# A change to a kernel

A Trainium2 kernel in raw Bass. Each change is traced through the code before it is run; then its result is given, and at the end why.

## The inputs

From the reference program:

~~~python
D_MODEL = 1024
BATCH = 1
SEQ = 256
DEPTH = 4
N_MIXERS = 3
EXPAND = 2
D_INNER = EXPAND * D_MODEL
CONF_KERNEL = 31
SHORT_KERNEL = 3
FOX_HEADS = 16
FOX_HEAD_DIM = D_INNER // FOX_HEADS
Q_BLOCK = 128
NORM_EPS = 1e-6
N_A = (DEPTH + 2) // 3
N_B = (DEPTH + 1) // 3
N_C = DEPTH // 3
DEPTH_2 = 1
HEAD_DIM = 64
REL_BUCKETS = 32
REL_MAX_DIST = 2048
A_HEADS = 8
A_IDX_HEADS = 4
A_IDX_DIM = 64
A_TOPK_MAX = 256
B_HEADS = 8
B_KV_HEADS = 2
B_GROUP = B_HEADS // B_KV_HEADS
B_CMP_LEN = 32
B_CMP_STRIDE = 16
B_SEL_LEN = 64
B_SEL_TOPK_MAX = 16
B_WINDOW = 512
B_Q_BLOCK = 64
C_GROUPS = ((128, 1), (512, 4), (2048, 16))
C_HEADS_PER_GROUP = 4
C_HEADS = C_HEADS_PER_GROUP * len(C_GROUPS)
C_PAD = 2048
REL_HEADS = A_HEADS + B_HEADS + C_HEADS
D_FF = ((8 * D_MODEL + 3 * 256 - 1) // (3 * 256)) * 256
IN_TOTAL = sum(IN_SIZES)
_gather_rows = jax.vmap(lambda a, i: a[i])
_drawn_inputs = setup_inputs
def setup_inputs(seed=0):
    out = dict(first_inputs(seed))
    for name, value in second_inputs(seed + 1).items():
        if name != "x":
            out[name + "_2"] = value
    return out
def setup_inputs(seed=0):
    import zlib
    import numpy as np
    out = dict(_drawn_inputs(seed))
    spreads = {}
    factors = {'a_conv_b': 3.17,
     'a_ln_b': 5.69,
     'b_q_norm': 3.242,
     'b_k_norm': 3.532,
     'qk_norm_g_2': 2.785}
    for name, (base, spread) in spreads.items():
        noise = np.random.default_rng([zlib.crc32(name.encode()), seed]).standard_normal(out[name].shape)
        drawn = base * np.exp(spread * noise) if base else spread * noise
        out[name] = jnp.asarray(drawn.astype(out[name].dtype))
    for name, factor in factors.items():
        out[name] = (out[name] * factor).astype(out[name].dtype)
    return out
~~~

## The kernel

This version passes the check below. Parts that the changes do not touch are left out, as marked.

~~~python
from contextlib import ExitStack
import numpy as np
import concourse.bass as bass
from concourse import mybir
F32 = mybir.dt.float32
F32R = mybir.dt.float32r
ALU = mybir.AluOpType
ACT = mybir.ActivationFunctionType
AX = mybir.AxisListType.X
P = 128
S = 256
TB = S // P
D = 1024
KD = D // P
E = 2048
# ... lines 16 to 18 left out
TAPS = 31
TAPS_DVE = 20
TAPS_POOL = TAPS - TAPS_DVE
# ... lines 22 to 27 left out
NCMP = (S - 32) // 16 + 1
# ... lines 29 to 61 left out
    for tb in range(TB):
# ... lines 63 to 66 left out
        for half in range(2):
# ... lines 68 to 78 left out
def program(nc, t, out):
    ctx = ExitStack()
    with ctx:
# ... lines 82 to 88 left out
        def sem(name):
            return ctx.enter_context(nc.semaphore(name))
        cst = sb("cst", C_END)
        ident = cst[:, C_ID:C_ID + P]
# ... lines 93 to 99 left out
        std = sb("std", 2 * S)
        rr = sb("rr", 2 * S)
# ... lines 102 to 129 left out
        convw = sb("convw", 2 * TAPS * KE)
# ... lines 131 to 148 left out
        Lb = scratch[:, 0:6 * 384].rearrange("p (r w) -> p r w", w=384)
        PT = scratch[:, 2304:2304 + 6 * 384].rearrange("p (r w) -> p r w", w=384)
        bank = [ctx.enter_context(nc.psum_tensor(f"bank{i}", [P, 512], F32)) for i in range(8)]
# ... lines 152 to 164 left out
        mstat = small[:, 64:64 + 18].rearrange("p (r n) -> p r n", r=3)
# ... lines 166 to 176 left out
        half_done = sem("half_done")
# ... lines 178 to 208 left out
        def wait(eng, s, value):
            if value > 0:
                eng.wait_ge(s, value)
# ... lines 212 to 216 left out
        def unit_in(w, segments, dve=False, plain=False):
            parts, at = [], 0
# ... lines 219 to 224 left out
        def unit_block(w, nk, c0, dve=True):
# ... lines 226 to 229 left out
        def unit_rows(w, k0, nk, c0, width, per, dve=True):
# ... lines 231 to 257 left out
        def hs(u):
            return range(first_half[u], first_half[u + 1] if u + 1 < len(first_half) else len(halves))
# ... lines 260 to 278 left out
        def split_ready(pe, h):
            pe.wait_ge(hi_done, n_hi[h])
            if halves[h][4]:
                pe.wait_ge(lo_dve, n_dve(h))
            else:
                pe.wait_ge(lo_pool, n_hi[h] - n_dve(h))
        hi_at, dve_at, pool_at = [0], [0], [0]
        def hi_to(act, h_last):
            while hi_at[0] <= min(h_last, len(halves) - 1):
                h = hi_at[0]
                hi_at[0] += 1
                if not is_split(h):
                    continue
                u, src, k, n, _ = halves[h]
                landed(act, u)
                q = n_hi[h] - 1
                if q >= HALVES:
                    act.wait_ge(half_done, splits[q - HALVES] + 1)
                nc.scalar.copy(piece(whi, h)[:, :, 0:n], src).then_inc(hi_done, 1)
# ... lines 298 to 306 left out
        def lo_dve_to(dve, h_last):
            lo_to(dve, nc.vector, dve_at, True, lo_dve, h_last)
        def lo_pool_to(pool, h_last):
            lo_to(pool, nc.gpsimd, pool_at, False, lo_pool, h_last)
        groups = []
# ... lines 312 to 352 left out
        def plan_fox(ph):
# ... lines 354 to 358 left out
            for s, (kind, i) in enumerate(FOX_PAIRS):
                c0 = (3 if kind == "z" else 2) * E + i * 4 * P
# ... lines 361 to 374 left out
        m_rb, m_n, m_mix = sem("m_rb"), sem("m_n"), sem("m_mix")
        m_hi, m_lo, m_ev = sem("m_hi"), sem("m_lo"), sem("m_ev")
        br_used, br_sum, mix_s, mixed = sem("br_used"), sem("br_sum"), sem("mix_s"), sem("mixed")
        oh_done, ol_done, mh_done, ml_done = sem("oh_done"), sem("ol_done"), sem("mh_done"), sem("ml_done")
# ... lines 379 to 582 left out
        def norm_dve_all(dve, ph, ks=range(KD)):
# ... lines 584 to 616 left out
        def proj_T(pe, g, u, first=False, ph=0, at=None, at_k=None, between=None):
# ... lines 618 to 643 left out
        def proj_wide(pe, m, u, first=False, ph=0):
# ... lines 645 to 670 left out
        def proj_N_split(pe, g, u):
            b = take_bank(pe, g)
            for a, h in enumerate(hs(u)):
                split_ready(pe, h)
                wh, wl = piece(whi, h), piece(wlo, h)
                for tb in range(TB):
                    o, ts = b[:, tb * S:(tb + 1) * S], slice(tb * P, (tb + 1) * P)
                    for k in range(4):
                        first, end = a == 0 and k == 0 and tb == 0, a == 1 and k == 3
# ... lines 680 to 688 left out
        def out_unit(pe, n, i, hi, lo, nk, ready, base):
# ... lines 690 to 704 left out
            for a, h in enumerate(hs(u)):
# ... lines 706 to 708 left out
                for k in range(KD):
# ... lines 710 to 712 left out
                    first, end = kk == 0 and a == 0, kk == nk - 1
# ... lines 714 to 717 left out
        def out_pe_ffn(pe, n):
            for d in range(2):
                for k0, u in n["out"][d]:
                    for i, h in enumerate(hs(u)):
                        split_ready(pe, h)
                        wh, wl = piece(whi, h), piece(wlo, h)
                        ks = range(k0 + 2 * i, k0 + 2 * i + 2)
# ... lines 725 to 728 left out
                        for tb in range(TB):
                            o, ts = bank[4 + 2 * d + tb][:, :], slice(tb * P, (tb + 1) * P)
# ... lines 731 to 739 left out
        def act_ahead(act, u):
            hi_to(act, ahead(u))
# ... lines 742 to 818 left out
        def conf_act(act, n):
# ... lines 820 to 846 left out
            for c in range(KE):
                act.wait_ge(u_done, j * KE + c + 1)
                for i in range(TAPS_POOL):
# ... lines 850 to 863 left out
                    bias = cols[:, ROWB + j * KE + c:ROWB + j * KE + c + 1] if i == 0 else 0.0
                    nc.scalar.activation(tmp[:, m % 4, :], src, ACT.Identity, scale=taps[:, j, k, c:c + 1],
                                         bias=bias).then_inc(tmp_done, 1)
# ... lines 867 to 900 left out
        def conf_pool(pool, n):
            j = n["j"]
            lo_pool_to(pool, last(n["vg"][0][1]))
            for c in range(KE):
                first = (j * KE + c) * TAPS_POOL
# ... lines 906 to 929 left out
        def conf_dve(dve, n):
# ... lines 931 to 967 left out
            for gi, cs in enumerate(TILE_GROUPS):
# ... lines 969 to 973 left out
                pair = len(cs) == 2
# ... lines 975 to 1020 left out
            nc.vector.scalar_tensor_tensor(l_var, l_sums[:, :, 1], 1.0 / E, l_msq, ALU.mult, ALU.subtract).then_inc(var_done, 1)
            def diagonal(i, col):
                for tb in range(TB):
                    nc.vector.tensor_scalar(l_diag[i][:, tb * P:(tb + 1) * P], ident, col[:, tb:tb + 1], None, ALU.mult).then_inc(stat_diag, 1)
# ... lines 1025 to 1030 left out
            def centre(q):
                nc.vector.tensor_tensor(yb[:, 2 * q:2 * q + 2, :], yb[:, 2 * q:2 * q + 2, :], both(3), ALU.add).then_inc(dc_done, 1)
# ... lines 1033 to 1037 left out
            for q in range(KE // 2 + 2):
                if q + 2 < KE // 2:
                    centre(q + 2)
                if q < KE // 2:
                    dve.wait_ge(dc_done, j * (KE // 2) + q + 1)
                    nc.vector.tensor_tensor(yb[:, 2 * q:2 * q + 2, :], yb[:, 2 * q:2 * q + 2, :], both(2), ALU.mult).then_inc(dn_done, 1)
# ... lines 1044 to 1050 left out
        def conf_pe(pe, n):
# ... lines 1052 to 1061 left out
            def stats_turned():
                pe.wait_ge(mean_done, j + 1)
                nc.tensor.transpose(bank[7][:, 0:P], x_sums[:, 0:P], ident)
                nc.tensor.transpose(bank[7][:, P:S], x_sums[:, P:S], ident).then_inc(stat_tr, 1)
# ... lines 1066 to 1068 left out
            for c in range(KE):
# ... lines 1070 to 1082 left out
                for q in SUMS.get(c, ()):
                    pair_sums(q)
                if c in Z_BEHIND:
                    i = Z_BEHIND[c]
                    wait(pe, sz_done, j * 8 + i if i else 0)
# ... lines 1088 to 1090 left out
            pe.wait_ge(shift_done, j + 1)
            proj_T(pe, *n["z"][3], at=z_bank(n, 3))
            pe.wait_ge(sz_done, j * 8 + 2)
            proj_T(pe, *n["z"][4], at=z_bank(n, 4), at_k={(1, 1): lambda: pair_sums(6)})
            proj_T(pe, *n["z"][5], at_k={(0, 2): lambda: pair_sums(7), (0, 7): stats_turned, (1, 3): lambda: spread(0), (1, 6): lambda: spread(1)})
            proj_T(pe, *n["z"][6])
# ... lines 1097 to 1104 stand in the diff
                self.bias_laid = sem(f"{name}_bias_laid")
                self.n_laid = [2 * sum(1 for x in jobs[:i] for part in x["parts"] if "lay" in part) for i in range(len(jobs) + 1)]
                self.nm_done = sem(f"{name}_max_ready")
                self.exp_done = sem(f"{name}_exp_done")
                self.norm_done = sem(f"{name}_probs_ready")
                self.tr_done = sem(f"{name}_probs_transposed")
# ... lines 1111 to 1116 stand in the diff
                return bank[self.o_banks[tile % len(self.o_banks)]]
            def summed(self, p):
                if not self.paired or p < 0:
                    return p + 1
                j = max(i for i in range(len(self.jobs)) if self.first[i] <= p)
                j0 = j - self.jobs[j]["half"]
                return self.first[j0] + 2 * (p - self.first[j]) + self.jobs[j]["half"] + 1
        BLOCKS = ((0, P), (P, 3 * P))
        def spans(part):
            return ((0, NCMP), (P, P + NCMP)) if part.get("cmp") else BLOCKS
        def qk_pe(pe, A, j, ready=None):
            job = A.jobs[j]
            for s, v in job.get("waits", []):
                pe.wait_ge(s, v)
            for i, part in enumerate(job["parts"]):
                p = A.first[j] + i
                wait(pe, A.ttr_done, 2 * (p - 1))
                b = bank[2 + p % 2]
                more = part.get("more", [])
                for tb, (c0, c1) in enumerate(spans(part)):
                    mm = nc.tensor.matmul(b[:, c0:c1], part["q"][:, tb * P:(tb + 1) * P], part["k"][:, 0:c1 - c0],
                                          start=(tb == 0), stop=not more, skip_group_check=True)
                for m, (l, r) in enumerate(more):
                    for tb, (c0, c1) in enumerate(spans(part)):
                        mm = nc.tensor.matmul(b[:, c0:c1], l(tb), r(tb), start=False, stop=(m == len(more) - 1), skip_group_check=True)
                mm.then_inc(A.s_ready, 1)
        def lay_dve(dve, A, j):
            for i, part in enumerate(A.jobs[j]["parts"]):
                p = A.first[j] + i
# ... lines 1146 to 1152 stand in the diff
            for i, part in enumerate(job["parts"]):
                p = A.first[j] + i
                dve.wait_ge(A.s_ready, p + 1)
                if "lay" in part:
                    dve.wait_ge(A.bias_laid, A.n_laid[j + 1])
# ... lines 1158 to 1168 stand in the diff
            if job.get("joint"):
# ... lines 1170 to 1175 stand in the diff
            act.wait_ge(A.nm_done, j + 1)
            for i, part in enumerate(job["parts"]):
# ... lines 1178 to 1184 stand in the diff
            r = j % 3
            n = len(job["parts"])
            dve.wait_ge(A.exp_done, 2 * A.first[j + 1])
            s = sstat[:, r, :].rearrange("p (b i) -> p b i", b=2)[:, :, 0:n]
            f = fstat[:, r, :].rearrange("p (b i) -> p b i", b=2)[:, :, 0:n]
            if job.get("joint"):
                chain(dve, nc.vector.tensor_reduce(jstat[:, r, 2:4], s, AX, ALU.add))
                s, f = jstat[:, r, 2:4], fstat[:, r, 0:2]
            chain(dve, nc.vector.tensor_scalar(s, s, 1e-30, None, ALU.max))
            chain(dve, nc.vector.reciprocal(f, s))
            if job.get("gate") is not None:
                chain(dve, nc.vector.tensor_tensor(f, f, job["gate"], ALU.mult))
            for i, part in enumerate(job["parts"]):
# ... lines 1198 to 1219 stand in the diff
                p = A.first[j] + i
                act.wait_ge(A.tr_done, p + 1)
                wait(act, A.pv_done, A.summed(p - 6))
                rows_, w = (NCMP, S) if part.get("cmp") else (P, 3 * P)
                nc.scalar.copy(PT[0:rows_, p % 6, 0:w], A.tr_bank(p)[0:rows_, 0:w]).then_inc(A.pt_copied, 1)
        def pv_pe(pe, A, j):
            job = A.jobs[j]
            tile, half, mw = job["tile"], job["half"], job["width"]
            for s, v in job.get("v_waits", []):
                pe.wait_ge(s, v)
            if half == 0:
                wait(pe, A.o_done, A.o_base + tile - 1 if tile >= 2 else 0)
            o = A.o_bank(tile)[64 * half:64 * half + mw, :]
            n = len(job["parts"])
            for i, part in enumerate(job["parts"]):
                p = A.first[j] + i
                pe.wait_ge(A.pt_copied, p + 1)
                if part.get("cmp"):
# ... lines 1238 to 1241 left out
                mm.then_inc(A.pv_done, 1)
        def pv_pair_pe(pe, A, j):
            pair = A.jobs[j:j + 2]
            tile = pair[0]["tile"]
            for job in pair:
                for s, v in job.get("v_waits", []):
                    pe.wait_ge(s, v)
            wait(pe, A.o_done, A.o_base + tile + 1 - len(A.o_banks))
            n = len(pair[0]["parts"])
            out = [A.o_bank(tile)[64 * a:64 * a + HD, :] for a in range(2)]
            for i in range(n):
                pe.wait_ge(A.pt_copied, A.first[j + 1] + i + 1)
                parts = [job["parts"][i] for job in pair]
                slot = [(A.first[j + a] + i) % 6 for a in range(2)]
                if parts[0].get("cmp"):
                    for a in range(2):
                        nc.tensor.matmul(out[a][:, 0:S], parts[a]["v"](0), PT[0:NCMP, slot[a], 0:S], start=(i == 0), stop=(i == n - 1))\
                            .then_inc(A.pv_done, 1)
                    continue
                for a in range(2):
                    nc.tensor.matmul(out[a][:, 0:S], parts[a]["v"](0), PT[:, slot[a], 0:S], start=(i == 0), stop=False)
                for a in range(2):
                    nc.tensor.matmul(out[a][:, P:S], parts[a]["v"](1), PT[:, slot[a], S:S + P], start=False, stop=(i == n - 1))\
                        .then_inc(A.pv_done, 1)
# ... lines 1266 to 1283 left out
        for h in range(FH):
            part = {"q": qk[:, h, 0, :], "k": qk[:, h, 1, :], "lay": lambda at, tb, h=h: lay_forget(at, tb, h),
                    "v": lambda sblk, h=h: vb[:, sblk, h * P:(h + 1) * P]}
            fox_jobs.append({"parts": [part], "tile": h, "half": 0, "width": P, "waits": [(f_n, 4 * (h // 2) + 4)],
# ... lines 1288 to 1304 left out
        def fox_act(act, n):
# ... lines 1306 to 1308 left out
            def gates_log(act):
                raw_wait(act, n["ph"], 0)
                nc.scalar.activation(fw[:, 0, :], fw[:, 1, :], ACT.Identity, bias=fb).then_inc(f_e, 1)
# ... lines 1312 to 1314 left out
                nc.scalar.activation(fw[:, 1, :], fw[:, 1, :], ACT.Exp, scale=-1.0).then_inc(f_e, 1)
                act.wait_ge(f_e, 3)
                nc.scalar.activation(fw[:, 1, :], fw[:, 1, :], ACT.Ln, bias=1.0).then_inc(f_e, 1)
            def root(stage):
                act.wait_ge(f_ss, 8 * stage + 8)
                nc.scalar.activation(std[:, :], bank[7][:, :], ACT.Sqrt, scale=1.0 / FD, bias=eps).then_inc(f_std, 1)
# ... lines 1321 to 1383 left out
        def fox_dve(dve, n):
# ... lines 1385 to 1390 left out
            def scale(s):
# ... lines 1392 to 1461 left out
        def fox_pe(pe, n):
# ... lines 1463 to 1498 left out
            def v_half(k0, h):
                split_ready(pe, h)
                wh, wl = piece(whi, h), piece(wlo, h)
                for kk in range(2):
                    k = k0 + kk
                    for tb in range(TB):
                        o, ts = bank[tb][:, :], slice(tb * P, (tb + 1) * P)
# ... lines 1506 to 1618 left out
        def short_dve(dve, n):
# ... lines 1620 to 1622 left out
            for c in range(KE):
# ... lines 1624 to 1658 left out
                nc.vector.tensor_tensor(y_slot(dve, n["y0"] + c), src[:, 0:S], cac[:, c % 2, :], ALU.mult).then_inc(y_raw, 1)
# ... lines 1660 to 1675 left out
        SLOTS = {0: (0,), 1: (1,), 2: (2,), 3: (3,), 6: (4,), 7: (5,), 8: (6, 7), 9: (8,), 10: (9,), 11: (10,), 12: (11,), 13: (12,), 14: (13,)}
# ... lines 1677 to 1687 left out
        AQ, BQ, KS, KW, CQ, CK = 2, 4, 6, 7, 8, 11
# ... lines 1689 to 1691 left out
        rest = vb_flat[:, TB * 1116:TB * E]
# ... lines 1693 to 1708 left out
        def q_of(s0, h):
            half = h % 2
# ... lines 1711 to 1715 left out
        jobs = []
        for hh in range(C_SLOTS):
            parts = []
# ... lines 1719 to 1722 left out
            jobs.append({"parts": parts, "joint": True, "tile": hh // 2, "half": hh % 2, "width": HD})
        for h in range(B_H):
            g = h // (B_H // B_G)
            parts = [{"cmp": True, "q": q_of(BQ, h), "k": half_of(kcT, h)[:, g * NCMP:(g + 1) * NCMP],
                      "bias": lambda tb: cst[:, C_CMP + tb * NCMP:C_CMP + (tb + 1) * NCMP],
                      "v": lambda sblk, g=g: vcN[:, g, :]},
                     {"q": q_of(BQ, h), "k": half_of(qk[:, KS, g, :], h), "bias": bias_of(A_H + h),
                      "v": lambda sblk, g=g: vflat[:, sblk, V_S + g * HD:V_S + (g + 1) * HD]},
                     {"q": q_of(BQ, h), "k": half_of(qk[:, KW, g, :], h), "bias": bias_of(A_H + h),
                      "v": lambda sblk, g=g: vflat[:, sblk, V_W + g * HD:V_W + (g + 1) * HD]}]
            jobs.append({"parts": parts, "gate": gate_s[:, :, 3 * h:3 * h + 3], "tile": 2 + h // 2, "half": h % 2, "width": HD})
        for h in range(A_H):
            part = {"q": q_of(AQ, h), "k": half_of(qk[:, 0, 0, :], h), "bias": bias_of(h),
                    "more": [(lambda tb: ident_r, lambda tb: amask[:, 0:P] if tb == 0 else amask[:, P:3 * P])],
                    "v": lambda sblk: vflat[:, sblk, V_A:V_A + HD]}
            jobs.append({"parts": [part], "tile": 6 + h // 2, "half": h % 2, "width": HD})
        NJ = len(jobs)
        jobs[0]["waits"] = [(m_n, NORMED), (T_loaded, 16 * ROWS_APART)]
# ... lines 1741 to 1759 stand in the diff
        def mix_copy(act, n, f, a):
            u = n["mix"][f][1]
            act.wait_ge(half_done, hs(u)[a] + 1)
            nc.scalar.copy(mixt(2 * f)[:, a, :], mix_bank(n, f, a)[:, S:2 * S]).then_inc(mix_copied, 1)
        def mix_add(dve, n, f, a):
            dve.wait_ge(mix_copied, 2 * f + a + 1)
            nc.vector.tensor_tensor(mixt(2 * f)[:, a, :], mix_bank(n, f, a)[:, 0:S], mixt(2 * f)[:, a, :], ALU.add).then_inc(m_mix, 1)
        def o_high(act, j):
            ts = HI_AT.get(j, ())
            if ts:
                act.wait_ge(AM.o_done, ts[-1] + 1)
                y0 = Y_AT[ts[0]]
                nc.scalar.copy(y_hi[:, y0:y0 + len(ts), :], oT[:, ts[0]:ts[-1] + 1, :]).then_inc(oh_done, 1)
        def o_low(dve, j):
            ts = LO_AT.get(j, ())
            if ts:
                dve.wait_ge(oh_done, list(LO_AT).index(j) + 1)
# ... lines 1777 to 1797 stand in the diff
                for odd in range(2):
                    own = (SEL + 1 - odd) // 2
                    pairs = c_sel[:, 32 * odd:32 * odd + 2 * own].bitcast(F32).rearrange("p (g a) -> p g a", a=2).unsqueeze(3).to_broadcast((P, own, 2, HD))
                    to = sel.rearrange("p (g a e) -> p g a e", a=2, e=HD)[:, odd:SEL:2, :, :]
                    nc.scalar.copy(to, pairs).then_inc(m_hi, 1)
            def index_relu(i):
                for m in range(2 * (i - 5), 2 * (i - 4)):
                    act.wait_ge(i_s, m + 1)
                    wait(act, i_a, m - 3)
# ... lines 1807 to 1809 left out
            def square_heads(src):
                q = count[0]
                wait(act, m_ss, q - 3)
                nc.scalar.activation(msq[q % 4], src, ACT.Square).then_inc(m_sq, 1)
                count[0] += 1
            for i, (kind, g, u) in enumerate(n["in"]):
# ... lines 1816 to 1825 left out
                if kind == "raw":
                    slot = qk[:, SLOTS[i][0], :, :].rearrange("p a t -> p (a t)")
# ... lines 1828 to 1833 left out
                    elif i >= 4:
                        nc.scalar.copy(slot, b[:, :]).then_inc(m_raw, 1)
# ... lines 1836 to 1872 left out
                if i == 15:
                    act.wait_ge(m_ss, NORMED)
                    nc.scalar.activation(std[:, :], bank[7][:, :], ACT.Sqrt, scale=1.0 / HD, bias=eps).then_inc(m_std, 1)
                    nc.scalar.activation(kstd, bank[4][:, 64:94], ACT.Sqrt, scale=1.0 / HD, bias=eps).then_inc(m_std, 1)
                if i == 16:
                    act.wait_ge(m_rr, 1)
                    for at, part in zip(mrr, (m_rows, m_low)):
                        nc.scalar.copy(at[part, :], rr[part, :]).then_inc(m_hi, 1)
                if i == 10:
                    for g2 in range(2):
                        act.wait_ge(k_mm, 5)
                        nc.scalar.copy(vcN[:, g2, :], bank[5][0:NCMP, 64 + 64 * g2:128 + 64 * g2]).then_inc(k_v, 1)
            for f in range(BEFORE):
# ... lines 1886 to 1904 stand in the diff
            for p, (h, _, _, _) in enumerate(n["br"]):
                hi_to(act, h + 3)
                if p < 6:
# ... lines 1908 to 1914 stand in the diff
            out_act(act, n)
        def br_bank(p):
            return bank[(2, 3, 0, 1, 4, 5, 6, 7, 2, 3, 0, 1)[p]]
        def mix_high(act, d2):
            act.wait_ge(mixed, d2 + 1)
# ... lines 1920 to 1924 left out
        def mixers_dve(dve, n):
            rms_dve(dve, n["ph"])
            lo_dve_to(dve, last(n["in"][1][2]))
            for i in range(4):
# ... lines 1929 to 1940 left out
                nc.vector.tensor_tensor(qk[:, SLOTS[i][0], :, :], bank[g % 2][:, :].rearrange("p (a t) -> p a t", t=S),
                                        rr_both(), ALU.mult).then_inc(m_ev, 1)
# ... lines 1943 to 1958 left out
            for m in range(8):
# ... lines 1960 to 1965 left out
                if h == 0:
                    nc.vector.tensor_scalar(at, rel4[:, m % 4, 0:w], vflat[:, tb, V_IW:V_IW + 1], None, ALU.mult).then_inc(i_a, 1)
                else:
                    nc.vector.scalar_tensor_tensor(at, rel4[:, m % 4, 0:w], vflat[:, tb, V_IW + h:V_IW + h + 1], at,
                                                   ALU.mult, ALU.add).then_inc(i_a, 1)
            dve.wait_ge(i_a, 8)
            for tb in range(TB):
                at = isc[:, 0:P] if tb == 0 else isc[:, P:3 * P]
                mk = cst[:, C_MASK + P:C_MASK + S] if tb == 0 else cst[:, C_MASK:C_MASK + S]
                nc.vector.tensor_tensor(at, at, mk, ALU.add).then_inc(i_a, 1)
# ... lines 1976 to 1978 left out
            for r in range(TOPK // 8):
                for tb in range(TB):
                    at = isc[:, 0:P] if tb == 0 else isc[:, P:3 * P]
                    wait(dve, i_top, done[tb])
# ... lines 1983 to 1985 left out
                for tb in range(TB):
                    at = isc[:, 0:P] if tb == 0 else isc[:, P:3 * P]
                    wait(dve, i_top, done[tb])
                    nc.vector.match_replace(at, best[:, tb, :], at, -3.0e38).then_inc(i_top, 1)
# ... lines 1990 to 1992 left out
            for tb in range(TB):
                at = slice(0, P) if tb == 0 else slice(P, 3 * P)
                nc.vector.tensor_scalar(amask[:, at], isc[:, at], -2.0e38, NEG, ALU.is_gt, ALU.mult).then_inc(i_m, 1)
            nc.vector.tensor_copy(ident_r, ident).then_inc(i_m, 1)
            dve.wait_ge(m_std, 1)
            nc.vector.reciprocal(rr[:, :], std[:, :]).then_inc(m_rr, 1)
# ... lines 1999 to 2001 left out
            nc.vector.scalar_tensor_tensor(kcT, kraw, cols[:, QK2 + 3:QK2 + 4], kstd, ALU.mult, ALU.mult).then_inc(k_fin, 1)
            for i, (at, part, other) in enumerate(zip(mrr, (m_rows, m_low), (m_low, m_rows))):
                dve.wait_ge(m_hi, 3 + i)
                nc.vector.tensor_tensor(at[other, :], rr[part, :], at[part, :].bitcast(F32), ALU.subtract).then_inc(m_lo, 1)
            gain = {0: cols[:, QK2 + 1:QK2 + 2], AQ: gq[:, 1:2], BQ: gq[:, 2:3], KS: cols[:, QK2 + 3:QK2 + 4],
                    CQ: gq[:, 3:4], CK: cols[:, QK2 + 5:QK2 + 6]}
            def scale(m, q, b):
# ... lines 2009 to 2013 left out
                nc.vector.scalar_tensor_tensor(flat, flat, gcol, b[:, 0:wd], ALU.mult, ALU.mult).then_inc(m_n, 1)
            order_q = EARLY + LATE
            for at in SPREAD:
                for m in SPREAD[at]:
                    scale(m, order_q[m], bank[2 + m % 4])
                if at >= NU:
                    lo_dve_to(dve, hs(n["mix"][1][1])[at - NU])
                    mix_add(dve, n, 0, at - NU)
                elif at == NU - 2:
                    lo_dve_to(dve, last(n["mix"][0][1]))
# ... lines 2024 to 2050 stand in the diff
                dve.wait_ge(mix_s, p + 1)
                gt = mixt(2 * p)
                nc.vector.tensor_tensor(gt, gt, br_bank(p)[:, :].rearrange("p (a t) -> p a t", t=S), ALU.mult).then_inc(br_used, 1)
                dve.wait_ge(br_used, p + 1)
                if 4 <= p < 8:
                    nc.vector.tensor_tensor(gt, gt, mixt(2 * (p - 4)), ALU.add).then_inc(br_sum, 1)
                if p >= 8:
                    dve.wait_ge(br_sum, p - 7)
                    nc.vector.tensor_tensor(gt, gt, mixt(2 * (p - 4)), ALU.add).then_inc(mixed, 1)
# ... lines 2060 to 2063 left out
        def bass_view(ap):
            got = []
            for g in range(B_G):
                a = ap[:, g, 0:S]
                got.append(bass.AP(tensor=a.tensor, offset=a.offset, ap=[list(a.ap[0]), [16, NCMP], [2, LC]]))
            return got
        def mixers_pe(pe, n):
            def sums(q):
                pe.wait_ge(m_sq, q + 1)
                c0 = C_E2 + 30 - 2 * (q // 4)
                nc.tensor.matmul(bank[7][32 * (q % 4):32 * (q % 4) + 32, :], cst[:, c0:c0 + 32], msq[q % 4],
                                 start=(q < 4), stop=(q >= NORMED - 4)).then_inc(m_ss, 1)
            def spreads(i):
                for m in SPREAD.get(i, ()):
# ... lines 2078 to 2080 left out
                    wait(pe, m_n, m - 3)
# ... lines 2082 to 2086 left out
            for i, (kind, g, u) in enumerate(n["in"]):
# ... lines 2088 to 2107 left out
                if 4 <= i < 8:
                    if i == 4:
                        pe.wait_ge(m_ev, 2)
                    for m in range(2 * (i - 4), 2 * (i - 3)):
                        tb, h = divmod(m, IDX_H)
                        wait(pe, i_r, m - 1)
                        half = h % 2
# ... lines 2115 to 2128 left out
                if i == 9:
# ... lines 2130 to 2132 left out
                    for g2 in range(B_G):
                        nc.tensor.transpose(bank[5][0:NCMP, 64 + 64 * g2:128 + 64 * g2], vcT[0:64, g2 * NCMP:(g2 + 1) * NCMP],
                                            ident[0:64, 0:64]).then_inc(k_mm, 1)
            while pend:
                sums(pend.pop(0))
            for f in range(BEFORE):
                for a in range(2):
                    mix_half(pe, n, f, a)
                    spreads(NU + 2 * f + a)
            def branch(p):
                h, c, ends, tiles = n["br"][p]
                b = br_bank(p)
                if p < 2:
                    pe.wait_ge(AM.ttr_done, 2 * NP)
                elif p < 4:
                    pe.wait_ge(m_mix, 24)
                elif p < 6 or p == 7:
                    pe.wait_ge(AM.pt_copied, NP)
                elif p == 6:
# ... lines 2152 to 2158 stand in the diff
                    cs = slice(c + a * P, c + (a + 1) * P)
                    mm = products(b[:, a * S:(a + 1) * S], [((wh[:, k, cs], wl[:, k, cs]), (y_hi[:, y, :], h_lo[:, l, :]))
# ... lines 2161 to 2179 stand in the diff
        NAT_AT_GU = (8, 10, 12, 14)
        h_copied, h_added = sem("h_copied"), sem("h_added")
        def ffn_act(act, n):
            rms_act(act, n["ph"])
            for i, (g, u) in enumerate(n["gu"]):
                if i == 2:
                    for r in range(4):
                        norm_high(act, n["ph"], r, u)
                act_ahead(act, u)
# ... lines 2189 to 2200 left out
                wait(act, y_raw, n["y0"] + i - 1 if i >= 2 else 0)
# ... lines 2202 to 2208 left out
        def ffn_dve(dve, n):
            rms_dve(dve, n["ph"])
            for i, (g, u) in enumerate(n["gu"]):
# ... lines 2212 to 2226 left out
                nc.vector.tensor_tensor(y_slot(dve, n["y0"] + i), src[:, S:2 * S], sg[:, i % 2, :], ALU.mult).then_inc(y_raw, 1)
# ... lines 2228 to 2360 left out
~~~

## The check

Each version is built for the chip and then run in the instruction-level simulator with its race detector on. The run must end, and the outputs must be finite and agree with the reference within bounds. A version can fail by a data race, a semaphore race, a deadlock, NaN or inf, wrong values, a read of memory that it has not written, or a refusal by the build. The simulator fills memory that was never written with NaN and refuses most reads of bytes that still belong to an earlier tile. The race detector takes semaphore waits and drains, with what follows from them, as order. Queue order serves between TensorE's matmuls and transposes, except in the row-tile case below; on another engine it does not order a compute instruction's write after an earlier compute instruction's read, whatever the distance. It also counts as data races, when nothing orders them, two engines on one PSUM bank and 32-partition quadrant, reads included; two matmuls from different row tiles of one tiling mode into one bank and quadrant; and two Pool instructions in which different Q7 cores both read or both write the same 16 partitions, the cores being counted from each operand's start partition. A wait on an engine's compute instruction covers its earlier compute instructions. Most reads of SBUF or PSUM bytes last written under another tensor's name are refused, padding included.

## Change 1, to the kernel above

~~~diff
--- before.py
+++ after.py
@@ -1097,8 +1097,9 @@
             proj_T(pe, *n["z"][7])
             out_pe(pe, n, y_hi, y_lo, KE, y_split, n["y0"])
         class Jobs:
-            def __init__(self, name, jobs, o_done, o_base=0, tr_banks=(4, 5), o_banks=(6, 7), paired=False):
+            def __init__(self, name, jobs, o_done, o_base=0, tr_banks=(4, 5), o_banks=(6, 7), paired=False, slots=None):
                 self.jobs, self.tr_banks, self.o_banks, self.paired = jobs, tr_banks, o_banks, paired
+                self.slots = slots or [Lb[:, i, :] for i in range(6)]
                 self.first = [sum(len(x["parts"]) for x in jobs[:i]) for i in range(len(jobs) + 1)]
                 self.s_ready = sem(f"{name}_logits_ready")
                 self.ttr_done = sem(f"{name}_bias_added")
@@ -1111,6 +1112,8 @@
                 self.pt_copied = sem(f"{name}_transposes_copied")
                 self.pv_done = sem(f"{name}_values_summed")
                 self.o_done, self.o_base = o_done, o_base
+            def slot(self, p):
+                return self.slots[p % len(self.slots)]
             def tr_bank(self, p):
                 return bank[self.tr_banks[p % len(self.tr_banks)]]
             def o_bank(self, tile):
@@ -1146,7 +1149,7 @@
                 if "lay" in part:
                     wait(dve, A.tr_done, p - 5)
                     for tb, (c0, c1) in enumerate(BLOCKS):
-                        part["lay"](Lb[:, p % 6, c0:c1], tb).then_inc(A.bias_laid, 1)
+                        part["lay"](A.slot(p)[:, c0:c1], tb).then_inc(A.bias_laid, 1)
         def scores_dve(dve, A, j):
             job = A.jobs[j]
             r = j % 3
@@ -1158,11 +1161,15 @@
                 else:
                     wait(dve, A.tr_done, p - 5)
                 for tb, (c0, c1) in enumerate(spans(part)):
-                    bias = Lb[:, p % 6, c0:c1] if "lay" in part else part["bias"](tb)
-                    nc.vector.tensor_tensor_reduce(Lb[:, p % 6, c0:c1], bank[2 + p % 2][:, c0:c1], bias, 1.0,
+                    bias = A.slot(p)[:, c0:c1] if "lay" in part else part["bias"](tb)
+                    nc.vector.tensor_tensor_reduce(A.slot(p)[:, c0:c1], bank[2 + p % 2][:, c0:c1], bias, 1.0,
                                                    -3.0e38, ALU.add, ALU.max, mstat[:, r, 3 * tb + i:3 * tb + i + 1])\
                         .then_inc(A.ttr_done, 1)
             dve.wait_ge(A.ttr_done, 2 * A.first[j + 1])
+            max_dve(dve, A, j)
+        def max_dve(dve, A, j):
+            job = A.jobs[j]
+            r = j % 3
             n = len(job["parts"])
             m = mstat[:, r, :].rearrange("p (b i) -> p b i", b=2)[:, :, 0:n]
             d = nstat[:, r, :].rearrange("p (b i) -> p b i", b=2)[:, :, 0:n]
@@ -1170,6 +1177,44 @@
                 chain(dve, nc.vector.tensor_reduce(jstat[:, r, 0:2], m, AX, ALU.max))
                 m, d = jstat[:, r, 0:2], nstat[:, r, 0:2]
             nc.vector.tensor_scalar(d, m, -1.0, 1e29, ALU.mult, ALU.min).then_inc(A.nm_done, 1)
+        def qk_pair_pe(pe, A, J, i):
+            pair = A.jobs[2 * J:2 * J + 2]
+            if i == 0:
+                for job in pair:
+                    for s, v in job.get("waits", []):
+                        pe.wait_ge(s, v)
+            wait(pe, A.ttr_done, 2 * (A.first[2 * J] + 2 * i))
+            parts = [job["parts"][i] for job in pair]
+            more = parts[0].get("more", [])
+            for tb in range(TB):
+                for a, part in enumerate(parts):
+                    c0, c1 = spans(part)[tb]
+                    mm = nc.tensor.matmul(bank[2 + a][:, c0:c1], part["q"][:, tb * P:(tb + 1) * P], part["k"][:, 0:c1 - c0],
+                                          start=(tb == 0), stop=not more, skip_group_check=True)
+                    if tb and not more:
+                        mm.then_inc(A.s_ready, 1)
+            for m in range(len(more)):
+                for a, part in enumerate(parts):
+                    l, r = part["more"][m]
+                    for tb, (c0, c1) in enumerate(spans(part)):
+                        mm = nc.tensor.matmul(bank[2 + a][:, c0:c1], l(tb), r(tb), start=False, stop=(m == len(more) - 1), skip_group_check=True)
+                    if m == len(more) - 1:
+                        mm.then_inc(A.s_ready, 1)
+        def scores_pair_dve(dve, A, J, i):
+            dve.wait_ge(A.s_ready, A.first[2 * J] + 2 * i + 2)
+            for a in range(2):
+                j = 2 * J + a
+                part = A.jobs[j]["parts"][i]
+                p = A.first[j] + i
+                wait(dve, A.tr_done, p + 1 - len(A.slots))
+                for tb, (c0, c1) in enumerate(spans(part)):
+                    nc.vector.tensor_tensor_reduce(A.slot(p)[:, c0:c1], bank[2 + a][:, c0:c1], part["bias"](tb), 1.0,
+                                                   -3.0e38, ALU.add, ALU.max, mstat[:, j % 3, 3 * tb + i:3 * tb + i + 1])\
+                        .then_inc(A.ttr_done, 1)
+        def max_pair_dve(dve, A, J):
+            dve.wait_ge(A.ttr_done, 2 * A.first[2 * J + 2])
+            for j in (2 * J, 2 * J + 1):
+                max_dve(dve, A, j)
         def exps_act(act, A, j):
             job = A.jobs[j]
             r = j % 3
@@ -1178,7 +1223,7 @@
                 p = A.first[j] + i
                 for tb, (c0, c1) in enumerate(spans(part)):
                     nm = nstat[:, r, tb:tb + 1] if job.get("joint") else nstat[:, r, 3 * tb + i:3 * tb + i + 1]
-                    nc.scalar.activation(Lb[:, p % 6, c0:c1], Lb[:, p % 6, c0:c1], ACT.Exp, bias=nm, scale=1.0,
+                    nc.scalar.activation(A.slot(p)[:, c0:c1], A.slot(p)[:, c0:c1], ACT.Exp, bias=nm, scale=1.0,
                                          accum_out=sstat[:, r, 3 * tb + i:3 * tb + i + 1]).then_inc(A.exp_done, 1)
         def norm_dve(dve, A, j):
             job = A.jobs[j]
@@ -1198,22 +1243,20 @@
                 p = A.first[j] + i
                 for tb, (c0, c1) in enumerate(spans(part)):
                     fac = fstat[:, r, tb:tb + 1] if job.get("joint") else fstat[:, r, 3 * tb + i:3 * tb + i + 1]
-                    nc.vector.tensor_scalar(Lb[:, p % 6, c0:c1], Lb[:, p % 6, c0:c1], fac, None, ALU.mult)\
+                    nc.vector.tensor_scalar(A.slot(p)[:, c0:c1], A.slot(p)[:, c0:c1], fac, None, ALU.mult)\
                         .then_inc(A.norm_done, 1)
-        def tr_pe(pe, A, j, which=(0, 1, 2)):
+        def tr_pe(pe, A, j):
             for i, part in enumerate(A.jobs[j]["parts"]):
-                if i not in which:
-                    continue
                 p = A.first[j] + i
                 pe.wait_ge(A.norm_done, 2 * p + 2)
                 wait(pe, A.pt_copied, p + 1 - len(A.tr_banks))
                 b = A.tr_bank(p)
                 if part.get("cmp"):
                     for tb in range(TB):
-                        mm = nc.tensor.transpose(b[0:NCMP, tb * P:(tb + 1) * P], Lb[:, p % 6, tb * P:tb * P + NCMP], ident)
+                        mm = nc.tensor.transpose(b[0:NCMP, tb * P:(tb + 1) * P], A.slot(p)[:, tb * P:tb * P + NCMP], ident)
                 else:
                     for m in range(3):
-                        mm = nc.tensor.transpose(b[:, m * P:(m + 1) * P], Lb[:, p % 6, m * P:(m + 1) * P], ident)
+                        mm = nc.tensor.transpose(b[:, m * P:(m + 1) * P], A.slot(p)[:, m * P:(m + 1) * P], ident)
                 mm.then_inc(A.tr_done, 1)
         def pt_act(act, A, j):
             for i, part in enumerate(A.jobs[j]["parts"]):
@@ -1741,19 +1784,18 @@
         jobs[C_SLOTS]["waits"] = [(k_fin, 1)]
         jobs[C_SLOTS]["v_waits"] = [(k_v, 3)]
         jobs[C_SLOTS + B_H]["waits"] = [(i_m, 3)]
-        AM = Jobs("m", jobs, sem("m_output_used"), tr_banks=(4, 5, 7), o_banks=(6,), paired=True)
+        AM = Jobs("m", jobs, sem("m_output_used"), tr_banks=(4, 5, 7), o_banks=(6,), paired=True,
+                  slots=[Lb[:, i, :] for i in range(6)] + [rest[:, 384 * i:384 * (i + 1)] for i in range(3)]
+                  + [std[:, 0:384], rr[:, 0:384], convw[:, 512:896]])
+        NPAIR = NJ // 2
         BEFORE = 2
-        SHARE = [1] * NJ
         SPREAD = {NU - 2: range(0, 4), NU - 1: range(4, 8), NU: range(8, 12), NU + 1: range(12, NORMED)}
-        HI_AT = {13: (0, 1), 14: (2, 3), 15: (4, 5), 16: (6,), 18: (7,), 20: (8,), 21: (9,)}
-        LO_AT = {14: (0, 1), 15: (2, 3), 16: (4, 5), 17: (6,), 19: (7,), 21: (8,), 22: (9,)}
+        HI_AT = {6: (0, 1), 7: (2, 3), 8: (4, 5), 9: (6, 7), 10: (8,), 11: (9,)}
+        LO_AT = {J + 1: ts for J, ts in HI_AT.items()}
         Y_AT = [8, 9, 10, 11, 12, 13, 14, 15, 0, 1]
         L_AT = [12, 13, 14, 15, 20, 21, 8, 9, 10, 11]
         NP = sum(len(x["parts"]) for x in jobs)
-        assert 2 * BEFORE + sum(SHARE) == 24 and len(SHARE) == NJ
-        def filler_at(j):
-            m = 2 * BEFORE + sum(SHARE[:j])
-            return [divmod(i, 2) for i in range(m, m + SHARE[j])]
+        assert BEFORE + NPAIR == 12
         mix_copied = sem("mix_copied")
         def mix_bank(n, f, a):
             return bank[(n["mix"][0][0] + 2 * f + a) % 2]
@@ -1777,21 +1819,23 @@
                 y0, l0 = Y_AT[ts[0]], L_AT[ts[0]]
                 nc.vector.tensor_tensor(h_lo[:, l0:l0 + len(ts), :], oT[:, ts[0]:ts[-1] + 1, :],
                                         y_hi[:, y0:y0 + len(ts), :].bitcast(F32), ALU.subtract).then_inc(ol_done, 1)
-        def mix_half(pe, n, f, a):
+        def mix_half(pe, n, f, a, ks=range(KD)):
             g, u = n["mix"][0][0], n["mix"][f][1]
             b = mix_bank(n, f, a)
-            if f == 0:
-                wait(pe, *groups[g - 2 + a])
-            else:
-                pe.wait_ge(m_mix, 2 * f + a - 1)
             h = hs(u)[a]
-            split_ready(pe, h)
+            if ks[0] == 0:
+                if f == 0:
+                    wait(pe, *groups[g - 2 + a])
+                else:
+                    pe.wait_ge(m_mix, 2 * f + a - 1)
+                split_ready(pe, h)
             wh, wl = piece(whi, h), piece(wlo, h)
-            for k in range(KD):
+            for k in ks:
                 nc.tensor.matmul(b[:, :], wh[:, k, :], xhl[:, k, :, :].rearrange("p s t -> p (s t)"), start=(k == 0), stop=False,
                                  skip_group_check=True)
                 mm = nc.tensor.matmul(b[:, 0:S], wl[:, k, :], xh[:, k, :], start=False, stop=(k == KD - 1), skip_group_check=True)
-            mm.then_inc(half_done, 1)
+            if ks[-1] == KD - 1:
+                mm.then_inc(half_done, 1)
         def mixers_act(act, n):
             rms_act(act, n["ph"])
             def spread_rows():
@@ -1886,19 +1930,24 @@
                 act_ahead(act, n["mix"][f][1])
                 for a in range(2):
                     mix_copy(act, n, f, a)
-            for j in range(NJ + 1):
-                if j < NJ:
-                    for f, a in filler_at(j):
-                        hi_to(act, hs(n["mix"][f][1])[a] + 3)
-                    exps_act(act, AM, j)
-                if j >= 1:
-                    pt_act(act, AM, j - 1)
-                if j < NJ:
-                    for f, a in filler_at(j):
-                        if a == 1:
-                            act_ahead(act, n["mix"][f][1])
-                        mix_copy(act, n, f, a)
-                o_high(act, j)
+            for J in range(NPAIR + 2):
+                f = BEFORE + J
+                if J >= 2:
+                    pt_act(act, AM, 2 * J - 3)
+                if 1 <= J <= NPAIR:
+                    act_ahead(act, n["mix"][f - 1][1])
+                    mix_copy(act, n, f - 1, 1)
+                if J < NPAIR:
+                    hi_to(act, hs(n["mix"][f][1])[0] + 3)
+                if 1 <= J <= NPAIR:
+                    exps_act(act, AM, 2 * J - 1)
+                    pt_act(act, AM, 2 * J - 2)
+                if J < NPAIR:
+                    hi_to(act, hs(n["mix"][f][1])[1] + 3)
+                    mix_copy(act, n, f, 0)
+                    exps_act(act, AM, 2 * J)
+                if J <= NPAIR:
+                    o_high(act, J)
             def gates(p):
                 nc.scalar.activation(mixt(2 * p), mixt(2 * p), ACT.Sigmoid).then_inc(mix_s, 1)
             act.wait_ge(m_mix, 24)
@@ -1908,7 +1957,7 @@
                     gates(2 * p)
                     gates(2 * p + 1)
                 if p == 1:
-                    o_high(act, NJ + 1)
+                    o_high(act, NPAIR + 1)
                 if p >= 9:
                     mix_high(act, p - 9)
             mix_high(act, 3)
@@ -2024,27 +2073,37 @@
             lo_dve_to(dve, hs(n["mix"][2][1])[0])
             dve.wait_ge(g_s, 1)
             mix_add(dve, n, 1, 0)
-            for j in range(NJ + 2):
-                if j < NJ:
-                    scores_dve(dve, AM, j)
+            for J in range(NPAIR + 2):
+                f = BEFORE + J
+                three = J < NPAIR and len(jobs[2 * J]["parts"]) == 3
+                if J < NPAIR:
+                    scores_pair_dve(dve, AM, J, 0)
+                    if not three:
+                        max_pair_dve(dve, AM, J)
                 else:
-                    lo_dve_to(dve, n["br"][0][0] + 1 + j - NJ)
-                if 1 <= j <= NJ:
-                    norm_dve(dve, AM, j - 1)
-                if j < NJ:
-                    for f, a in filler_at(j):
-                        lo_dve_to(dve, hs(n["mix"][f][1])[a] + 2)
-                if j == 0:
-                    mix_add(dve, n, 1, 1)
-                elif j <= NJ:
-                    for f, a in filler_at(j - 1):
-                        mix_add(dve, n, f, a)
-                if j >= 2 and jobs[j - 2]["half"] == 1:
-                    tile = jobs[j - 2]["tile"]
-                    dve.wait_ge(AM.pv_done, AM.first[j - 1])
+                    lo_dve_to(dve, n["br"][0][0] + 1 + J - NPAIR)
+                if J <= NPAIR:
+                    mix_add(dve, n, f - 1, 1)
+                if 1 <= J <= NPAIR:
+                    norm_dve(dve, AM, 2 * J - 2)
+                if three:
+                    scores_pair_dve(dve, AM, J, 1)
+                if J < NPAIR:
+                    lo_dve_to(dve, hs(n["mix"][f][1])[0] + 2)
+                if three:
+                    scores_pair_dve(dve, AM, J, 2)
+                    max_pair_dve(dve, AM, J)
+                if J >= 2:
+                    tile = J - 2
+                    dve.wait_ge(AM.pv_done, AM.first[2 * J - 2])
                     nc.vector.tensor_copy(oT[:, tile, :], AM.o_bank(tile)[:, 0:S]).then_inc(AM.o_done, 1)
-                o_low(dve, j)
-            o_low(dve, NJ + 2)
+                if 1 <= J <= NPAIR:
+                    norm_dve(dve, AM, 2 * J - 1)
+                if J < NPAIR:
+                    mix_add(dve, n, f, 0)
+                    lo_dve_to(dve, hs(n["mix"][f][1])[1] + 2)
+                o_low(dve, J)
+            o_low(dve, NPAIR + 2)
             for p, (h, _, _, _) in enumerate(n["br"]):
                 lo_dve_to(dve, h + (3 if p < 8 else 2))
                 dve.wait_ge(half_done, h + 1)
@@ -2152,7 +2211,7 @@
                     pe.wait_ge(AM.o_done, 10)
                 else:
                     pe.wait_ge(br_used, p - 7)
-                pe.wait_ge(ol_done, (1, 3, 7)[p // 4])
+                pe.wait_ge(ol_done, (1, 3, 6)[p // 4])
                 split_ready(pe, h)
                 wh, wl = piece(whi, h), piece(wlo, h)
                 for a in range(2):
@@ -2161,19 +2220,30 @@
                                                             for k, (y, l) in enumerate(tiles)])
                 if ends:
                     mm.then_inc(half_done, 1)
-            for j in range(NJ + 2):
-                if j < NJ:
-                    qk_pe(pe, AM, j)
-                    for f, a in filler_at(j):
-                        mix_half(pe, n, f, a)
+            for J in range(NPAIR + 2):
+                f = BEFORE + J
+                three = J < NPAIR and len(jobs[2 * J]["parts"]) == 3
+                if J < NPAIR:
+                    qk_pair_pe(pe, AM, J, 0)
+                    mix_half(pe, n, f, 0, range(0, 4))
                 else:
-                    branch(j - NJ)
-                if 1 <= j <= NJ:
-                    tr_pe(pe, AM, j - 1, (0, 1))
-                if j >= 2 and jobs[j - 2]["half"] == 1:
-                    pv_pair_pe(pe, AM, j - 3)
-                if 1 <= j <= NJ:
-                    tr_pe(pe, AM, j - 1, (2,))
+                    branch(J - NPAIR)
+                if three:
+                    qk_pair_pe(pe, AM, J, 1)
+                if three and J < 2:
+                    mix_half(pe, n, f, 0, range(4, KD))
+                if J >= 2:
+                    pv_pair_pe(pe, AM, 2 * J - 4)
+                if 1 <= J <= NPAIR:
+                    tr_pe(pe, AM, 2 * J - 2)
+                if three:
+                    qk_pair_pe(pe, AM, J, 2)
+                if J < NPAIR and not (three and J < 2):
+                    mix_half(pe, n, f, 0, range(4, KD))
+                if J < NPAIR:
+                    mix_half(pe, n, f, 1)
+                if 1 <= J <= NPAIR:
+                    tr_pe(pe, AM, 2 * J - 1)
             for p in range(2, 12):
                 branch(p)
             out_pe(pe, n, m_hl, m_hl[:, KD:2 * KD, :], KD, ml_done)
~~~

### Trace

1. The hunks in order.
- `Jobs` gains `slots` and `slot(p)`, defaulting to the six `Lb` slots.
- `lay_dve`, `scores_dve`, `exps_act`, `norm_dve` and `tr_pe` address `A.slot(p)`; `tr_pe` loses `which`.
- `max_dve` is split out of `scores_dve` (`mstat`, `jstat`, `nstat`, `nm_done`).
- New are `qk_pair_pe` (banks 2 and 3, `s_ready`), `scores_pair_dve` (`ttr_done`, `tr_done`) and `max_pair_dve`.
- `AM` gets twelve slots: six in `Lb`, three in `rest`, one each in `std`, `rr` and `convw`. `SHARE` and `filler_at` go; `HI_AT` and `LO_AT` are re-keyed by pair.
- `mix_half` takes `ks`, so it can be cut in two.
- The ACT, DVE and PE loops run over `J` in `range(NPAIR + 2)`; the `ol_done` threshold 7 becomes 6.

2. Counts. B tiles start at 2 and A tiles at 6, so C_SLOTS is 4 with tiles 0 and 1; B_H = A_H = 8 gives NJ = 20, NPAIR = 10 and BEFORE + NPAIR = 12. The C part loop is left out; its joint jobs are taken as three parts, one per group. Then `first[2J]` = 6J for J up to 6, NP = 44, and `three` holds for J = 0 to 5. Pairs 6 to 9 are A jobs with one part each.

3. Does a slot get overwritten before its transpose? The wait is `wait(dve, A.tr_done, p + 1 - len(A.slots))`, that is p - 11, and p - 12 was the previous holder. At p = 12 it needs 1, at p = 17 it needs 6. `tr_pe` for jobs 0 and 1 runs on PE in iteration 1, before iteration 2, and emits transposes in p order. The slot rotation closes.

4. Do banks 2 and 3 get rewritten early? `wait(pe, A.ttr_done, 2 * (A.first[2 * J] + 2 * i))` is 0, 4, 8 for J = 0 and 72 for J = 6, exactly the earlier parts' two increments each. `s_ready` reaches `first[2J] + 2i + 2`, as DVE expects. These agree.

5. Can the loops stall one another? Iteration 0 on PE: `qk_pair_pe(0,0)`, half of `mix_half(2,0)`, `qk_pair_pe(0,1)` at `ttr_done` 4, which DVE supplies in `scores_pair_dve(0,0)`. `mix_half(f,1)` waits for `m_mix` 2f, supplied by `mix_add(f - 1, 1)` in the same DVE iteration, before anything that needs that half. DVE's `norm_dve(2J - 2)` needs exps issued at the end of ACT iteration J - 1, and `norm_dve(2J - 1)` needs those in ACT iteration J. No cycle appears in the printed lines; HALVES is left out.

6. The three-deep statistics, `mstat` first. `scores_pair_dve` for job 2J+1 writes row (2J+1) % 3, the row that `max_dve(2J - 2)` read. Between them stands `norm_dve(2J - 3)`, whose `chain` calls make DVE wait on its own later instructions. For J = 1, job 0 is joint and its `mstat` reader is itself chained. Closed.

7. `nstat` next, for three-part pairs. `max_dve(2J + 1)` writes `nstat[:, (2J+1) % 3]`, the row of job 2J - 2, which ACT reads as `bias=nm`. At J = 3, job 7 and job 4 share row 1. Before `max_pair_dve(dve, AM, 3)` DVE runs `norm_dve(dve, AM, 4)`, whose `dve.wait_ge(A.exp_done, 2 * A.first[j + 1])` covers all exps of job 4. Job 2J's row belonged to job 2J - 3, normalised one iteration earlier. Closed for these.

8. Does the same wait stand first for the one-part pairs? There the order differs: `scores_pair_dve(dve, AM, J, 0)`, then `if not three: max_pair_dve(dve, AM, J)`, and only later `norm_dve(dve, AM, 2 * J - 2)`. At J = 6 the jobs are 12 and 13. Job 13 uses row 13 % 3 = 1, the row of job 10. With n = 1, `max_dve` writes columns 0 and 3 of that row. `exps_act(act, AM, 10)` reads columns 3·tb + i for i = 0, 1, 2, so columns 0 and 3 are among its bias operands.

9. What might order those exps before the write? They are the last compute in ACT iteration 5: `hi_to`, `mix_copy(act, n, f, 0)`, then `exps_act(act, AM, 2 * J)`.
- DVE's last `exp_done` wait before the write is in `norm_dve(9)`: it covers only job 9, through 2 × first[10] = 60.
- `mix_add(7,0)` waits for `mix_copied` 15, incremented ahead of `exps_act(10)`. The `hi_done` values needed by `lo_dve_to` also come from copies issued ahead of it.
- `scores_pair_dve(6,0)` waits for `s_ready` 38 and for `tr_done` 25 and 26, which belong to jobs 8 and earlier.
- `max_pair_dve` waits only for `ttr_done` 76, DVE's own count.

10. Could PE carry the order through `s_ready`? PE in iteration 5 waits for `pt_copied` 24 in `pv_pair_pe(6)`, `norm_done` for jobs 8 and 9, `pt_copied` up to 27 for p = 29 (from `pt_act(8)`, before `exps_act(10)`), `m_mix` 14, and split halves copied earlier on ACT. `qk_pair_pe(6,0)` adds `ttr_done` 72 and `i_m` 3. None is an event after the exps of job 10. The Trainium skill's overview page states that engines run in parallel and meet only through semaphores, so the ACT reads and the DVE write are unordered. Job 13 is not joint, so `max_dve` runs no chain for it, and a chain makes DVE wait only on its own instructions.

11. The remaining places. Job 12 writes row 0, whose job 9 was already normalised, so only the odd job of each pair is exposed; J = 7, 8 and 9 repeat the pattern. `sstat` rewritten by exps of 2J + 1 follows `norm_dve(2J - 2)` through `pt_act(2J - 2)` and `tr_done`. The `ol_done` threshold 6 equals the number of `LO_AT` entries. `mix_half` increments only with the last k. Other users of `rest`, `convw` and `std` are partly left out, so those borrowings cannot be settled here.

12. Forecast: the slots, PSUM counts and queue progress hold on the printed lines, but from pair 6 onward `max_dve` for the odd job overwrites a row of `nstat` that ACT's exponentials for job 2J - 2 may still read, with no wait between. The missing order holds on every schedule, so a data race is expected to be reported first.

Verdict before the run: it fails with a data race (chance of passing: 7 in 100).

### Result

The version failed with a data race.

~~~text
RaceCondition: Single-core race (core 0)
WRITE(small_68) without proper synchronization with prior op READ(small_68) which is Activation instruction #1215, but this WRITE is only synchronized with Activation instructions through #1214.
Prior Instruction I-18673 : ACT Activation wait:S[m_max_ready]>=11 out=[dt.float32@vb_60_set+2232:[[4096, 128], [1, 15]], dt.float32@small_68_set+110:[[256, 128], [1, 1]]] in=[dt.float32@vb_60_set+2232:[[4096, 128], [1, 15]], dt.float32@small_68_set+90:[[256, 128], [1, 1]], 1, 0] func=ActivationFunctionType.Exp  update:S[m_exp_done]++1
Current Instruction I-15326 : DVE TensorScalarPtr out=[dt.float32@small_68_set+90:[[256, 128], [3, 2]]] in=[dt.float32@small_68_set+70:[[256, 128], [3, 2]], -1, 100000000000000000000000000000] op0=AluOpType.mult reverse0=False op1=AluOpType.min reverse1=False apply_transpose=False is_tensor_scalar_addr=False is_scalar_tensor_tensor=False is_tensor_tensor_scan=False negate_second_output=False  update:S[m_max_ready]++1
~~~

## Trying a fix

Steps 8 to 10 found this. ACT's read at small+90 waits for m_max_ready 11, so it is job 10's first exponential; the DVE write there takes mstat at +70, row 1, hence job 13. A wait for the exponentials of job j - 3 is missing in max_pair_dve.

~~~diff
--- before.py
+++ after.py
@@ -1213,4 +1213,5 @@
                         .then_inc(A.ttr_done, 1)
         def max_pair_dve(dve, A, J):
+            wait(dve, A.exp_done, 2 * A.first[max(2 * J - 1, 0)])
             dve.wait_ge(A.ttr_done, 2 * A.first[2 * J + 2])
             for j in (2 * J, 2 * J + 1):
~~~

At J = 6 the wait is 2 * first[11] = 66, covering job 10; J = 7 to 9 are covered alike, and J = 0 waits for nothing. No cycle arises: DVE's next call, mix_add(f - 1, 1), already needs a later ACT copy. Later exp_done increments follow the counted ones on ACT. The main risk is a second race hidden until now, likely in the borrowed slots or the re-keyed output copies, whose other users are left out. Chance of passing: 69 in 100.

The patched version passed the check.

The passing run confirms that the missing wait was the fault and that the borrowed slots and re-keyed output copies hid no second one in the check; the patched version was not run on a chip. The wait cures the race and keeps the whole change. For three-part pairs it repeats the wait of `norm_dve(2J - 2)`. From pair 6 on it also holds job 2J's maximum, whose row needs nothing new; a wait before the odd job's `max_dve` alone would likely do.

## Why change 1 failed

The deciding rule is the Trainium skill's: engines run in parallel and meet only through semaphores. In the old loop `norm_dve(j - 3)`, with its wait for that job's exponentials, ran in iteration j - 2, before `scores_dve(j)` reused the row. A chip is therefore exposed too: an exponential may take another job's shift (not run).

The trace in hindsight. Steps 8 to 10 decided it, and they hold. Step 2 rested on the left-out C part loop; the message's vb+2232, slot 6 at p = 30, supports three parts per job before job 10. Step 11 left the borrowed `rest`, `std`, `rr` and `convw` slots open; the patched version keeps them and passes, which settles them for the checker only. Step 11's repeats at J = 7, 8 and 9 are not shown by the message, and the added wait covers those calls too.

To carry over. When a loop over jobs is reordered while per-job buffers keep their rotation (here `j % 3`), recheck for each job shape that the write that reuses a row is ordered, directly or through other engines, after the reading engine's last read of it.
